# A change to a kernel

A Trainium2 kernel in Tile. Each change is traced through the code before it is run; then its result is given, and at the end why.

## The inputs

From the reference program:

~~~python
D_MODEL = 1024
BATCH = 1
SEQ = 2048
DEPTH = 2
DEC_BATCH = 1
DEC_SEQ = 512
PAST_LEN = 128
N_EVEN = (DEPTH + 1) // 2
N_ODD = DEPTH // 2
A_HEAD_DIM = 128
A_W = D_MODEL // 2
A_HEADS = A_W // A_HEAD_DIM
B_KEY_DIM = 64
B_VAL_DIM = 128
B_HEADS = (D_MODEL // 2) // B_VAL_DIM
B_K_W = B_HEADS * B_KEY_DIM
B_V_W = B_HEADS * B_VAL_DIM
GK_RANK = 16
GLA_GATE_NORM = 16.0
C_HEAD_DIM = 64
C_W = D_MODEL // 2
C_HEADS = C_W // C_HEAD_DIM
C_KV_HEADS = C_HEADS // 4
C_GROUP = C_HEADS // C_KV_HEADS
C_KV_W = C_KV_HEADS * C_HEAD_DIM
WINDOW = 128
ATT_BLOCK = 128
ROPE_THETA = 10000.0
D_HEAD_DIM = 64
D_W = D_MODEL // 2
D_HEADS = D_W // D_HEAD_DIM
W_RANK = 32
A_RANK = 32
RWKV_LN_EPS = 64e-5
CHUNK = 64
ALPHA = (2 * DEPTH) ** 0.25
BETA = (8 * DEPTH) ** -0.25
EV_SIZES = (A_W, A_W, A_W, A_W, A_W, B_K_W, B_K_W, B_V_W, GK_RANK, GK_RANK, B_V_W)
EV_IN = sum(EV_SIZES)
D_SIZES = (D_W, D_W, D_W, W_RANK, W_RANK, A_RANK, D_W)
D_SLAB = sum(D_SIZES)
OD_IN = sum(OD_SIZES)
~~~

The reference program's inputs, by name, type and shape:

~~~text
x_prompt: float32 [1, 2048, 1024]
x_sample: float32 [1, 512, 1024]
c_prompt: float32 [1, 1024]
c_sample: float32 [1, 1024]
ev_w_mod: float32 [1, 1024, 3072]
ev_b_mod: float32 [1, 3072]
ev_w_in: float32 [1, 1024, 4128]
hgrn_lb_logits: float32 [2, 2, 512]
hgrn_norm: float32 [1, 512]
gla_w_gk: float32 [1, 2, 16, 256]
gla_b_gk: float32 [1, 2, 256]
gla_norm: float32 [1, 512]
ev_w_out: float32 [1, 1024, 1024]
ev_ln_g: float32 [1, 1024]
ev_ln_b: float32 [1, 1024]
od_w_mod: float32 [1, 1024, 3072]
od_b_mod: float32 [1, 3072]
od_w_in: float32 [1, 1024, 3424]
swa_sink: float32 [1, 8]
rwkv_mix: float32 [1, 2, 2144]
rwkv_w0: float32 [1, 2, 512]
rwkv_w_w2: float32 [1, 2, 32, 512]
rwkv_a0: float32 [1, 512]
rwkv_a_w2: float32 [1, 32, 512]
rwkv_k_k: float32 [1, 512]
rwkv_k_a: float32 [1, 512]
rwkv_r_k: float32 [1, 512]
rwkv_ln_w: float32 [1, 512]
rwkv_ln_b: float32 [1, 512]
od_w_out: float32 [1, 1024, 1024]
od_ln_g: float32 [1, 1024]
od_ln_b: float32 [1, 1024]
~~~

## The kernel

This version passes the check below. Parts that the changes do not touch are left out, as marked.

~~~python
import math
from contextlib import ExitStack
import numpy as np
import concourse.bass as bass
import concourse.tile as tile
from concourse import mybir
from concourse._compat import with_exitstack
F32 = mybir.dt.float32
F32R = mybir.dt.float32r
I32 = mybir.dt.int32
BF16 = mybir.dt.bfloat16
AF = mybir.ActivationFunctionType
ALU = mybir.AluOpType
PSUM = bass.MemoryType.PSUM
DRAM = bass.MemoryType.DRAM
D = 1024
KT = 8
NB = 512
CH = 128
# ... lines 20 to 32 left out
class Common:
    def __init__(self, ctx, tc, a, seqs):
# ... lines 35 to 39 left out
        for s, (o, n) in enumerate(seqs):
            self.blk_seq += [s] * (n // NB)
        nc = self.nc
        self.const = ctx.enter_context(tc.tile_pool(name="const", bufs=1))
        self.dram = ctx.enter_context(tc.tile_pool(name="dram", bufs=1, space=DRAM))
# ... lines 45 to 48 left out
        self.ident = self.load_const("ident", [128, 128])
        self.ones = self.const.tile([128, 128], F32, name="onesm")
        nc.vector.memset(self.ones, 1.0 / 128.0)
    def add(self, lane, gen):
        self.lanes.setdefault(lane, []).append(gen)
    def tick(self, n=1):
        for _ in range(n):
            for q in list(self.lanes.values()):
                while q:
# ... lines 58 to 62 left out
    def urgent(self, gen, offset):
        while True:
            with self.tc.high_priority(offset):
                try:
                    next(gen)
                except StopIteration:
                    return
            yield
    def drain(self, lane=None):
        while any(self.lanes.get(lane, []) if lane else [x for q in self.lanes.values() for x in q]):
# ... lines 73 to 76 left out
    def pool(self, ctx, name, bufs=1, side=None):
        return ctx.enter_context(self.tc.tile_pool(name=name, bufs=bufs, side=side, reuse_waits="tile"))
# ... lines 79 to 90 left out
    def tt(self, out, a, b, op, eng=None):
        (eng or self.nc.vector).tensor_tensor(out=out, in0=a, in1=b, op=op)
# ... lines 93 to 100 left out
    def mm(self, out, lhsT, rhs, start=True, stop=True):
        self.nc.tensor.matmul(out=out, lhsT=lhsT, rhs=rhs, start=start, stop=stop)
    def tr(self, out, in_):
        n = in_.shape[0]
        self.nc.tensor.transpose(out, in_, self.ident[0:n, 0:n])
# ... lines 106 to 114 left out
    def proj(self, w, h, ticks=1):
        hi, lo, n = w
        hh, hl = h
        ps = self.pp.tile([128, NB], F32, tag="pp", name="pp")
        for k in range(KT):
            if k in (0, 3, 6):
                self.tick(ticks)
            self.mm(ps[0:n], hi[:, k, 0:n], hh[:, k], start=(k == 0), stop=False)
            self.mm(ps[0:n], hi[:, k, 0:n], hl[:, k], start=False, stop=False)
            self.mm(ps[0:n], lo[:, k, 0:n], hh[:, k], start=False, stop=(k == KT - 1))
        return ps
    def mod_init(self):
        nc, a = self.nc, self.a
        S = len(self.seqs)
        c = self.const.tile([128, KT, S], F32, name="cT")
        nc.sync.dma_start(out=c, in_=a["cT"])
        self.cs = self.const.tile([128, KT, S], F32, name="cS")
        self.act(self.cs, c, AF.Sigmoid)
        self.tt(self.cs, c, self.cs, ALU.mult)
        self.mod = [self.const.tile([128, 24, S], F32, name=f"mod{l}") for l in range(2)]
        self.bmT = [self.load_const(f"bmodT{l}", [128, 24]) for l in range(2)]
    def mod_tiles(self, l, w, t0, nt):
        S = len(self.seqs)
        ps = self.pt.tile([128, nt, S], F32, tag="t", name="mps")
        for t in range(nt):
            for k in range(KT):
                self.mm(ps[:, t], w[:, k, t * 128:t * 128 + 128], self.cs[:, k], start=(k == 0), stop=(k == KT - 1))
        self.tt(self.mod[l][:, t0:t0 + nt], ps, self.bmT[l][:, t0:t0 + nt].unsqueeze(2).to_broadcast([128, nt, S]), ALU.add)
# ... lines 143 to 168 left out
    def gate_rows(self, l, pool):
# ... lines 170 to 172 left out
        for s in range(len(self.seqs)):
            g = pool.tile([128, 1024], F32, name=f"gt{s}")
            for hf in range(2):
                ps = self.psum()
                for j in range(4):
                    k = 4 * hf + j
                    dg = pool.tile([128, 128], F32, tag="dg", bufs=2, name="dg")
                    self.ts(dg, self.ident, self.mod[l][:, 16 + k, s:s + 1], None, ALU.mult)
                    self.mm(ps[:, j * 128:(j + 1) * 128], ones, dg)
                self.act(g[:, hf * NB:(hf + 1) * NB], ps, AF.Identity, bias=1.0)
            out.append(g)
        return out
    def out_proj(self, l, o_scr, x_src, emit_tile):
        tc, nc, a = self.tc, self.nc, self.a
        with ExitStack() as ctx:
# ... lines 188 to 205 left out
            for b in range(self.nblk):
# ... lines 207 to 211 left out
                for t in range(4):
                    tok = b * NB + t * 128
                    sl = slice(t * 128, t * 128 + 128)
# ... lines 215 to 218 left out
                    for hf in range(2):
                        cs = slice(hf * NB, hf * NB + NB)
                        ps = self.pp.tile([128, NB], F32, tag="pp", name="pp")
                        for k in range(KT):
                            if k in (0, 4):
                                self.tick()
                            self.mm(ps, oh[:, k, sl], whi[k][:, cs], start=(k == 0), stop=False)
                            self.mm(ps, oh[:, k, sl], wlo[k][:, cs], start=False, stop=False)
                            self.mm(ps, ol[:, k, sl], whi[k][:, cs], start=False, stop=(k == KT - 1))
                        self.tt(y[:, cs], ps, gt[s][:, cs], ALU.mult)
                        self.stt(y[:, cs], xt[:, cs], ALPHA, y[:, cs], ALU.mult, ALU.add)
                        nc.vector.bn_stats(st[:, hf], y[:, cs])
                    self.add("L", self.ln_tail(b, t, y, st, lng, lnb, emit_tile, (wk, sm)))
            self.drain()
    def ln_tail(self, b, t, y, st, lng, lnb, emit_tile, pools):
# ... lines 234 to 241 left out
        h = slice(0, 512)
        g = slice(512, 1024)
# ... lines 244 to 249 left out
class Even(Common):
# ... lines 251 to 258 left out
    def even_layer(self, mk_emit):
# ... lines 260 to 264 left out
        with ExitStack() as ctx:
# ... lines 266 to 269 left out
            self.rp = self.pool(ctx, "rp")
# ... lines 271 to 336 left out
        return self.wk.tile([128, n], dt, tag=tag, bufs=bufs, name=tag)
    def rt(self, tag):
        return self.rp.tile([128, NB], F32, tag=tag, bufs=5 if tag in ("qb", "dS") else 6, name=tag)
    def decay(self, lf, rows, rev, b, bc, cols, nch0):
# ... lines 341 to 350 left out
        self.tt(bc[rows].rearrange("p (c t) -> p c t", t=CH), b3,
                b3[:, :, mid:mid + 1].to_broadcast([bs.shape[0], 4, CH]), ALU.subtract)
        nc.vector.tensor_copy(cols[rows, nch0:nch0 + 4, 0], b3[:, :, mid])
        nc.vector.tensor_copy(cols[rows, nch0:nch0 + 4, 1], bc[rows].rearrange("p (c t) -> p c t", t=CH)[:, :, end])
    def silu_from(self, ps, out, tag="sg"):
# ... lines 356 to 358 left out
    def att(self, kf, qf, kb, qb):
        nc = self.nc
        at = self.wk.tile([128, 4, 128], F32, tag="at", bufs=1, name="at")
        bA, bB = self.abuf
        H = 64
        pa = self.pt.tile([128, 4, 128], F32, tag="t", name="pa")
        pb = self.pt.tile([128, 4, 64], F32, tag="t", name="pb")
        for c in range(4):
# ... lines 367 to 369 left out
            A, B, W = slice(o, o + H), slice(o + H, o + CH), slice(o, o + CH)
            self.mm(pa[0:H, c], kf[:, A], qf[:, W])
            self.mm(pa[H:CH, c], kb[:, B], qb[:, W])
            self.mm(pb[0:H, c], kb[:, A], qb[:, A])
            self.mm(pb[H:CH, c], kf[:, B], qf[:, B])
        mA = self.mask_a[:].bitcast(I32).unsqueeze(1).to_broadcast([128, 4, 64])
        mB = self.mask_b[:].bitcast(I32).unsqueeze(1).to_broadcast([128, 4, 64])
# ... lines 377 to 379 left out
        nc.scalar.copy(at[0:H, :, H:CH], pa[0:H, :, H:CH])
        nc.scalar.copy(at[H:CH, :, 0:H], pa[H:CH, :, 0:H])
# ... lines 382 to 385 left out
    def tok_major(self, src, tag, eng):
        ps = self.psum()
        for c in range(4):
            self.tr(ps[:, c * CH:(c + 1) * CH], src[:, c * CH:(c + 1) * CH])
        t = self.wt(tag)
        (self.nc.scalar.copy if eng == "a" else self.nc.vector.tensor_copy)(t, ps)
        return t
    def post(self, o, col, b):
# ... lines 394 to 399 left out
        ps = self.psum()
        self.mm(ps, self.ones, sq)
        rs = self.wt("sq2")
        self.act(rs, ps, AF.Ln, bias=self.eps6)
# ... lines 404 to 418 left out
    def hgrn(self, h):
        nc, a = self.nc, self.a
        W = [self.w_tile(a["w0"], h * 640 + 128 * j, 128) for j in range(5)]
        nch = self.T // CH
        cols = [self.sm.tile([128, nch, 2], F32, tag=f"cl{d}", name=f"cl{d}") for d in range(2)]
        every = slice(0, 128)
        for s, (o0, n) in enumerate(self.seqs):
            live, state = {}, {"z": None, "done": False}
            b0, b1 = o0 // NB, (o0 + n) // NB
            for b in range(b0, b1):
# ... lines 429 to 431 left out
                E, K, Q = {}, {}, {}
# ... lines 433 to 450 left out
                nc.scalar.copy(vT, ps)
# ... lines 452 to 454 left out
                for d in range(2):
                    Q[d] = self.wt("q0", bufs=2) if d == 0 else qb
                    self.stt(Q[d], q, self.nol[:, d, h:h + 1], E[d], ALU.mult, ALU.mult)
# ... lines 458 to 461 left out
                self.add("P", self.hgrn_block(h, b, c0, K, Q, vT, oT, dSb, cols, state, b == b1 - 1))
            self.add("B", self.hgrn_back(h, b0, b1, live, cols, state))
    def hgrn_block(self, h, b, c0, K, Q, vT, oT, dSb, cols, state, last):
# ... lines 465 to 471 left out
        at = yield from self.att(K[0], Q[0], K[1], Q[1])
        for d in range(2):
            p = self.psum()
            for c in range(4):
                sl = slice(c * CH, c * CH + CH)
                self.mm(p[:, sl], kt[d][:, sl], vtok[:, sl])
            if d == 0:
                dsf = self.wt("dsf")
                nc.scalar.copy(dsf, p)
            else:
                nc.scalar.copy(dSb, p)
            yield
        po = self.po.tile([128, NB], F32, tag="o", name="po")
        for c in range(4):
            sl = slice(c * CH, c * CH + CH)
# ... lines 487 to 496 left out
            self.mm(po[:, sl], vtok[:, sl], at[:, c], start=True, stop=z is None)
            if z is not None:
                self.mm(po[:, sl], st, Q[0][:, sl], start=False, stop=True)
            state["z"] = zn
            yield
        nc.scalar.copy(oT, po)
# ... lines 503 to 505 left out
    def hgrn_back(self, h, b0, b1, live, cols, state):
        nc = self.nc
        while not state["done"]:
            yield
        z = None
        for b in reversed(range(b0, b1)):
# ... lines 512 to 514 left out
            for c in reversed(range(4)):
                cc = b * 4 + c
                sl = slice(c * CH, c * CH + CH)
                em, eg = cols[1][:, cc, 0:1], cols[1][:, cc, 1:2]
                zn = self.wk.tile([128, 128], F32, tag="zb", bufs=2, name="zb")
                if z is not None:
# ... lines 521 to 525 left out
                    self.mm(po[:, sl], st, qb[:, sl])
# ... lines 527 to 529 left out
            w = slice(0, 3 * CH) if lastb else slice(0, NB)
# ... lines 531 to 533 left out
    def gla(self, h):
# ... lines 535 to 538 left out
        W = [self.w_tile(a["w0"], base + 128 * j, 128) for j in range(3)]
        nch = self.T // CH
        cols = self.sm.tile([128, nch, 2], F32, tag="cl0", name="cl0")
        HF = (slice(0, 64), slice(64, 128))
        for s, (o0, n) in enumerate(self.seqs):
            live, state = {}, {"done": False}
            b0, b1 = o0 // NB, (o0 + n) // NB
            for b in range(b0, b1):
# ... lines 547 to 550 left out
                if h == 0:
# ... lines 552 to 554 left out
                    nc.scalar.copy(zl[64:96], zl[0:32])
# ... lines 556 to 560 left out
                nc.scalar.copy(vT, ps)
                pz = self.psum()
                self.mm(pz, self.gw[:, h * 128:h * 128 + 128], zl)
# ... lines 564 to 590 left out
    def gla_block(self, h, k, q, vT, oT, dS, state, last):
# ... lines 592 to 596 left out
        at = yield from self.att(k[0:64], q[0:64], k[64:128], q[64:128])
        p = self.psum()
        for c in range(4):
            sl = slice(c * CH, c * CH + CH)
            self.mm(p[:, sl], kt[:, sl], vtok[:, sl])
        nc.scalar.copy(dS, p)
        yield
        po = self.po.tile([128, NB], F32, tag="o", name="po")
        for c in range(4):
            sl = slice(c * CH, c * CH + CH)
            self.mm(po[:, sl], vtok[:, sl], at[:, c])
        nc.scalar.copy(oT, po)
        if last:
            state["done"] = True
        yield
    def gla_back(self, h, b0, b1, live, cols, state):
        nc = self.nc
        HF = (slice(0, 64), slice(64, 128))
        while not state["done"]:
            yield
        z = [None, None]
        for i in range(4 * (b1 - b0)):
            for d in range(2):
                rows = HF[d]
                c = 4 * b0 + i if d == 0 else 4 * b1 - 1 - i
                zn = self.wk.tile([128, 128], F32, tag=f"zg{d}", bufs=2, name="zg")
                dS = live[c // 4][2].rearrange("p (c v) -> p c v", v=CH)[rows, c % 4]
                em, eg = cols[rows, c, 0:1], cols[rows, c, 1:2]
                if z[d] is None:
                    self.ts(zn[rows], dS, eg, None, ALU.mult)
                    nc.vector.memset(dS, 0.0)
                else:
                    self.stt(zn[rows], z[d][rows], em, dS, ALU.mult, ALU.add)
                    self.ts(zn[rows], zn[rows], eg, None, ALU.mult)
                    self.act(dS, z[d][rows], AF.Copy, scale=em)
                z[d] = zn
            if i % 2:
                yield
        for b in range(b0, b1):
            oT, qd, dS = live[b]
            po = self.po.tile([128, NB], F32, tag="o", name="po")
            for c in range(4):
                sl = slice(c * CH, c * CH + CH)
                self.mm(po[:, sl], dS[:, sl], qd[:, sl])
            self.tt(oT, po, oT, ALU.add)
            yield from self.post(oT, 4 + h, b)
def odd_cols():
    out = []
    for g in range(2):
        out += list(range(256 * g, 256 * g + 256))
        out += list(range(512 + 64 * g, 512 + 64 * g + 64))
        out += list(range(640 + 64 * g, 640 + 64 * g + 64))
        out += list(range(768 + 256 * g, 768 + 256 * g + 256))
    base = 1280
    sw = list(range(64, 128)) + list(range(0, 64))
    for p in range(4):
        for off, perm in ((0, None), (512, None), (1024, sw), (1632, sw)):
            o = base + off + 128 * p
            out += [o + j for j in (perm or range(128))]
    out += list(range(base + 1536, base + 1632))
    return np.array(out)
RC = 64
# ... lines 659 to 664 stand in the diff
        nc = self.nc
        self.x1_scr = self.dram.tile([self.T, 1024], F32, name="x1_scr")
        self.h1_scr = self.dram.tile([self.nblk, 2, 128, KT, NB], F32, name="h1_scr")
        def emit(b, t, y, pools):
            wk, sm = pools
            s = self.blk_seq[b]
            tok = b * NB + t * 128
            nc.sync.dma_start(out=self.x1_scr[tok:tok + 128, :], in_=y)
            h = wk.tile([128, KT, 128], F32, tag="h1", bufs=1, name="h1")
            hh = wk.tile([128, KT, 128], F32R, tag="h1h", bufs=1, name="h1h")
            hl = wk.tile([128, KT, 128], F32R, tag="h1l", bufs=1, name="h1l")
            for hf in range(2):
                ps = self.psum()
                for j in range(4):
                    k = hf * 4 + j
                    self.tr(ps[:, j * 128:(j + 1) * 128], y[:, k * 128:(k + 1) * 128])
                for j in range(4):
                    k = hf * 4 + j
                    sc, sh = self.mod[1][:, 8 + k, s:s + 1], self.mod[1][:, k, s:s + 1]
                    if hf == 0:
                        self.act(h[:, k], ps[:, j * 128:(j + 1) * 128], AF.Identity, bias=sh, scale=sc)
                    else:
                        self.ts(h[:, k], ps[:, j * 128:(j + 1) * 128], sc, sh, ALU.mult, ALU.add)
                yield
            self.act(hh, h, AF.Copy)
            self.tt(hl, h, hh, ALU.subtract, nc.gpsimd)
            ts = slice(t * 128, t * 128 + 128)
            nc.sync.dma_start(out=self.h1_scr[b, 0, :, :, ts], in_=hh[:].bitcast(F32))
            nc.sync.dma_start(out=self.h1_scr[b, 1, :, :, ts], in_=hl[:].bitcast(F32))
            yield
        return emit
    def get_h1(self, b):
        hh = self.hp.tile([128, KT, NB], F32R, tag="hh", name="hh")
        hl = self.hp.tile([128, KT, NB], F32R, tag="hl", name="hl")
        self.nc.sync.dma_start(out=hh[:].bitcast(F32), in_=self.h1_scr[b, 0])
        self.nc.sync.dma_start(out=hl[:].bitcast(F32), in_=self.h1_scr[b, 1])
        return hh, hl
    def rwkv_consts(self):
        nc, a = self.nc, self.a
        self.mixv = self.load_const("mix", [128, 17, 2])
        self.mixc = self.const.tile([128, 17], F32, name="mixc")
        self.tt(self.mixc, self.mixv[:, :, 0], self.mixv[:, :, 1], ALU.add)
        self.ts(self.mixc, self.mixc, -1.0, 1.0, ALU.mult, ALU.add)
        self.rv = self.load_const("rvec", [128, 8, 4])
        self.omka = self.const.tile([128, 4], F32, name="omka")
        self.ts(self.omka, self.rv[:, 4], -1.0, 1.0, ALU.mult, ALU.add)
        self.bones = self.load_const("bones", [128, 128])
        self.swones = self.load_const("swones", [128, 128])
        self.tiny = self.cst("k8ln2", 8.0 * math.log(2.0))
        self.eps64 = self.cst("eps64", 64e-5)
        nb = self.nblk
        self.z_scr = self.dram.tile([4, 2, nb, 128, 8, 256], F32, name="z_scr")
        self.v_scr = self.dram.tile([4, 2, nb, 64, 8, 128], F32, name="v_scr")
        self.g_scr = self.dram.tile([4, nb, 128, NB], F32, name="g_scr")
        self.bv_scr = self.dram.tile([4, nb, 128, NB], F32, name="bv_scr")
        self.l_scr = self.dram.tile([nb, 3, 96, NB], F32, name="l_scr")
        self.aq_scr = self.dram.tile([2, nb, 128, 4, NB], F32, name="aq_scr")
# ... lines 722 to 730 left out
    def layer1_proj(self):
        tc, nc, a = self.tc, self.nc, self.a
        T = self.T
        with ExitStack() as ctx:
            mkp = lambda n, b: ctx.enter_context(tc.tile_pool(name=n, bufs=b, space=PSUM, reuse_waits="tile"))
# ... lines 736 to 741 left out
            cp = self.pool(ctx, "cp1")
            lw = cp.tile([96, 3, 512], F32R, name="lw_s")
# ... lines 744 to 751 left out
            rst = cp.tile([128, 8, 65], BF16, name="rst65")
# ... lines 753 to 756 left out
            for d in range(2):
                t = cp.tile([128, 8, 65], F32, name=f"sf{d}")
# ... lines 759 to 763 left out
            for p, al in passes:
                rj = [] if p is None else ([4] if p == 0 else []) + [1, 0, 2, 3]
                W = {}
# ... lines 767 to 771 left out
                for s, (o0, n) in enumerate(self.seqs):
                    prev = None
                    for b in range(o0 // NB, (o0 + n) // NB):
                        h = self.get_h1(b)
                        z = {}
                        while self.rows_out > 1:
                            self.tick()
                        for j in rj:
# ... lines 780 to 782 left out
                            nc.scalar.copy(t[0:m, 1:NB + 1], ps[0:m])
# ... lines 784 to 789 left out
                        if prev is not None and rj:
                            self.add("R", self.rwkv_rows(p, *prev))
                            self.rows_out += 1
                        prev = (b, z)
                        for g, j in al:
                            while len(self.lanes.get("R", [])) > 3:
# ... lines 796 to 799 left out
                            nc.scalar.copy(x, ps)
                            self.add("R", self.attn_rows(g, b, j, x))
                    if rj:
                        for j, t in prev[1].items():
                            nc.gpsimd.memset(t[:, NB + 1:NB + 2], 0.0)
                        self.add("R", self.rwkv_rows(p, *prev))
                        self.rows_out += 1
            self.drain()
    def attn_rows(self, g, b, j, x):
# ... lines 809 to 819 left out
        sw = self.tmp()
        for r in range(0, m, 32):
            o = r + 32 if r % 64 == 0 else r - 32
            nc.sync.dma_start(out=sw[o:o + 32], in_=x[r:r + 32])
# ... lines 824 to 827 left out
        if j == 2:
            vp = self.psum()
            for c in range(4):
                self.tr(vp[:, c * 128:(c + 1) * 128], x[:, c * 128:(c + 1) * 128])
            vt = self.tmp()
            v4 = vt[:, 0:256].rearrange("p (c j) -> p c j", j=64)
            nc.scalar.copy(v4, vp.rearrange("p (c j) -> p c j", j=128)[:, :, 64:128])
# ... lines 835 to 839 left out
        self.tt(sw[0:m], sw[0:m], sin[0:m], ALU.mult)
        yield
        self.tt(xc[0:m], xc[0:m], sw[0:m], ALU.add)
# ... lines 843 to 847 left out
        for i, t in enumerate((hi, lo)):
# ... lines 849 to 865 left out
        return self.wk.tile([128, n], dt, tag=tag, bufs=bufs, name=tag)
    def tmp(self):
        return self.wk.tile([128, NB], F32, tag="tmp", bufs=TMP1, name="tmp")
    def rwkv_rows(self, p, b, z):
# ... lines 870 to 872 left out
        H0, H1 = slice(0, 64), slice(64, 128)
        if p == 0:
# ... lines 875 to 883 left out
            for j in range(3):
                r = slice(32 * j, 32 * j + 32)
# ... lines 886 to 896 left out
        ps = self.psum()
        self.mm(ps, self.bones, sq)
# ... lines 899 to 904 left out
        for j in range(3):
# ... lines 906 to 908 left out
            self.mm(ps, self.lw[:, j, p * 128:p * 128 + 128], t)
# ... lines 910 to 927 left out
        nc.scalar.copy(X2[H0], km[H0])
        nc.scalar.copy(X1[H1], km[H1])
# ... lines 930 to 934 left out
        ps = self.psum()
        self.mm(ps, self.swones, t)
# ... lines 937 to 942 left out
        for d in range(2):
            db = b if d == 0 else fb
            view = (lambda t: c64(t)) if d == 0 else (lambda t: c64(t)[:, ::-1, ::-1])
            G = self.wk.tile([128, 8, 65], F32, tag="G", bufs=1, name="G")
            fl = lambda t: t[:].rearrange("p c t -> p (c t)")
            nc.vector.tensor_tensor_scan(fl(G), fl(self.rst65), fl(self.sfb[d]), 0.0, ALU.mult, ALU.add)
            e1 = self.wk.tile([128, 8, 65], F32, tag="e1", bufs=1, name="e1")
            self.act(e1, G, AF.Exp, scale=-DEC)
            e2 = self.wk.tile([128, 8, 64], F32, tag="e2", bufs=1, name="e2")
            self.act(e2, G[:, :, 1:65], AF.Exp, scale=DEC)
            vv = v
            if d == 1:
                vv = self.tmp()
                nc.scalar.copy(vv, v[:, ::-1])
            yield
            nc.vector.tensor_copy(self.ecol[:, p, d, db * 8:db * 8 + 8], e1[:, :, 64])
            Z = self.wk.tile([128, 8, 256], F32, tag="Z", bufs=1, name="Z")
            self.tt(Z[:, :, 0:64], view(kk), e1[:, :, 0:64], ALU.mult)
            self.tt(Z[:, :, 64:128], view(r), e1[:, :, 1:65], ALU.mult, nc.gpsimd)
            self.tt(Z[:, :, 128:192], view(X1), e2, ALU.mult)
            self.tt(Z[:, :, 192:256], view(X2), e2, ALU.mult)
            nc.sync.dma_start(out=self.z_scr[p, d, db], in_=Z)
            yield
            vp = self.psum()
            for c in range(4):
                self.tr(vp[:, c * 128:(c + 1) * 128], vv[:, c * 128:(c + 1) * 128])
            vt = self.tmp()
            nc.scalar.copy(vt, vp)
            v4 = vt.rearrange("p (c j) -> p c j", j=128)
            for o in range(2):
                nc.sync.dma_start(out=self.v_scr[p, d, db, :, o::2], in_=v4[64 * o:64 * o + 64])
            yield
        self.rows_out -= 1
    def layer1_core(self):
        tc, nc, a = self.tc, self.nc, self.a
        with ExitStack() as ctx:
            cp = self.pool(ctx, "cp2")
            lp = self.pool(ctx, "lp2")
            self.wk = self.pool(ctx, "wk2", bufs=2)
            self.ap = self.pool(ctx, "ap2", bufs=2)
            mkp = lambda n, b: ctx.enter_context(tc.tile_pool(name=n, bufs=b, space=PSUM, reuse_waits="tile"))
            pg, pr, pT, pc = mkp("pg", 1), mkp("pr", 1), mkp("pT", 2), mkp("pc", 1)
            self.pa = mkp("pa", 2)
            self.pt = pr
            mk = cp.tile([128, 2, 64], F32, name="mk")
            nc.sync.dma_start(out=mk, in_=a["mk"])
            mS = mk[:, 0:1].to_broadcast([128, 4, 64])
            mI = mk[:, 1:2].to_broadcast([128, 4, 64])
            mb = cp.tile([128, 4, 16], F32, name="mkb")
            nc.sync.dma_start(out=mb, in_=a["mkb"])
            M0, M1, MO = (mb[:, i:i + 1].to_broadcast([128, 8, 16]) for i in range(3))
            ME = [mb[:, 3:4, i:i + 1].to_broadcast([128, 8, 16]) for i in range(2)]
            Q = (slice(0, 64), slice(64, 128))
            B1, B2 = (slice(0, 32), slice(64, 96)), (slice(32, 64), slice(96, 128))
            NS = 4
            every = slice(0, 128)
            def zeroed(name, shape, eng):
                t = cp.tile(shape, F32, name=name)
                eng.memset(t, 0.0)
                return t
# ... lines 1003 to 1017 stand in the diff
                    for i in range(n // NB):
# ... lines 1019 to 1107 stand in the diff
                nc.sync.dma_start(out=TC, in_=tms[n % 2][d].rearrange("c p t -> p c t"))
                yield
                small = lambda tag: lp.tile([128, 8, 32], F32, tag=tag, bufs=2, name=tag)
                te, tt, xs = small("TE"), small("TT"), small("XS")
                for i in range(2):
                    self.tt(te[:, :, 16 * i:16 * i + 16], TC, ME[i], ALU.mult)
                nc.vector.transpose(out=tt, in_=te)
                x = pT.tile([128, 8, 32], F32, tag="t", name="px")
                for c in range(8):
                    for g in range(4):
                        q = slice(32 * g, 32 * g + 32)
                        self.mm(x[q, c], LO[q, c], tt[q, c])
                nc.scalar.copy(xs, x)
                yield
                y = pT.tile([128, 8, 32], F32, tag="t", name="py")
                for c in range(8):
                    for g in range(4):
                        q = slice(32 * g, 32 * g + 32)
                        self.mm(y[q, c], xs[q, c], te[q, c])
                self.tt(te, te, y, ALU.add)
# ... lines 1128 to 1134 stand in the diff
                    for i in range(2):
                        self.mm(x[B2[i], c], OF[B1[i], c], tt[B1[i], c])
                xs = small("XS")
                nc.scalar.copy(xs[B2[0]], x[B2[0]])
                nc.vector.tensor_copy(xs[B2[1]], x[B2[1]])
                yield
                y = pT.tile([128, 8, 32], F32, tag="t", name="py")
                for c in range(8):
                    for i in range(2):
                        self.mm(y[B1[i], c], xs[B2[i], c], te[B2[i], c])
                nc.scalar.copy(tl[B1[0], :, B2[0]], y[B1[0]])
                nc.vector.tensor_copy(tl[B1[1], :, B2[1]], y[B1[1]])
                yield
                for hf in range(2):
                    GB, R, rho, sw = data.pop((n, d, hf))
                    t1 = pT.tile([128, 4, 128], F32, tag="t", name="t1")
                    for c in range(4):
                        self.mm(t1[:, c], tl[:, 4 * hf + c], R[:, c])
# ... lines 1153 to 1158 stand in the diff
                        q, o = Q[hd], Q[1 - hd]
                        f = pT.tile([128, 4, 128], F32, tag="t", name="fin")
                        for c in range(4):
                            self.mm(f[:, c], sw[hd][:, c], GB[hd][:, c])
                        self.tt(RX[q, :, 0:64], f[q, :, 0:64], rho[q], ALU.add)
                        self.tt(RX[q, :, 64:128], f[q, :, 64:128],
# ... lines 1165 to 1171 stand in the diff
            rx = {}
            S0 = [None, None]
            ns = [0, 0]
            acc = set()
            acc_scr = self.dram.tile([2, self.nblk, 128, NB], F32, name="acc_scr")
            def chain(n, d):
                p, b, first = steps[n]
                if first:
                    S0[d] = None
                od = self.wk.tile([128, NB], F32, tag=f"od{d}", bufs=1, name="od")
                o4 = od.rearrange("p (c t) -> p c t", t=RC)
                if d == 1:
                    o4 = o4[:, ::-1, ::-1]
                for hf in range(2):
                    while (n, d, hf) not in rx:
                        yield
                    RX, OH = rx.pop((n, d, hf))
                    for c in range(4):
                        k = c % 2
                        if k == 0:
                            po = pc.tile([128, 4, 64], F32, tag=f"c{d}", name="chain")
                            skips = 0
                        ss = SS[d][ns[d] % 2]
                        ns[d] += 1
                        skip = S0[d] is None
                        if not skip:
                            self.mm(po[:, k:3:2 - k], S0[d], RX[:, c].rearrange("p (a b) -> p a b", b=64))
                            self.tt(ss[Q[1], Q[0]], po[Q[1], 2], OH[Q[1], c, 64:128], ALU.add)
                            self.tt(ss[Q[0], Q[1]], po[Q[0], 2], OH[Q[0], c, 64:128], ALU.add)
                        else:
                            nc.vector.tensor_copy(ss[Q[1], Q[0]], OH[Q[1], c, 64:128])
# ... lines 1203 to 1209 stand in the diff
                        gc = b * 8 + 4 * hf + c
                        self.act(s0, tp, AF.Copy, scale=self.ecol[:, p, d, gc:gc + 1])
                        S0[d] = s0
                        yield
# ... lines 1214 to 1219 stand in the diff
                    while len(self.lanes.get("post", [])) > 1:
                        yield
                    o1 = self.wk.tile([128, NB], F32, tag="oacc", bufs=2, name="oacc")
                    nc.sync.dma_start(out=o1, in_=acc_scr[p % 2, nb_])
                    yield
                    yield
                    self.tt(o1, od, o1, ALU.add, nc.gpsimd)
                    self.add("post", self.rwkv_post(p, nb_, o1))
                else:
                    nc.sync.dma_start(out=acc_scr[p % 2, nb_], in_=od)
                    acc.add((p, nb_))
                yield
            self.add("X", self.attention())
            for n in range(N):
# ... lines 1234 to 1241 stand in the diff
        t1 = lambda: self.wk.tile([128, NB], F32, tag="ptmp", bufs=3, name="ptmp")
        ps = self.psum()
        self.mm(ps, self.bmean, o)
        c = t1()
        self.tt(c, o, ps, ALU.subtract)
        sq = t1()
        self.act(sq, c, AF.Square)
        yield
        ps = self.psum()
        self.mm(ps, self.bmean, sq)
        self.act(sq, ps, AF.Ln, bias=self.eps64)
        self.act(sq, sq, AF.Exp, scale=-0.5)
        g = t1()
        nc.sync.dma_start(out=g, in_=self.bv_scr[p, b])
        yield
        yield
        self.tt(c, c, sq, ALU.mult)
        self.ts(c, c, self.rv[:, 6, p:p + 1], self.rv[:, 7, p:p + 1], ALU.mult, ALU.add)
        yield
        self.tt(c, c, g, ALU.add, nc.gpsimd)
        g = t1()
        nc.sync.dma_start(out=g, in_=self.g_scr[p, b])
        yield
        self.tt(c, c, g, ALU.mult, nc.gpsimd)
        yield
        self.out_split(c, 4 + p, b)
        yield
    def attention(self):
        nc, a, ap = self.nc, self.a, self.ap
        msk = ap.tile([128, 384], F32, tag="amask", bufs=1, name="amask")
        nc.sync.dma_start(out=msk, in_=a["amask"])
        snk = ap.tile([128, 8], F32, tag="sink", bufs=1, name="sink")
        nc.sync.dma_start(out=snk, in_=a["sink"])
        nsk = ap.tile([128, 8], F32, tag="nsink", bufs=1, name="nsink")
        self.ts(nsk, snk, -1.0, None, ALU.mult)
        u = 0
        for g in range(2):
            for s, (o0, n) in enumerate(self.seqs):
                for b in range(o0 // NB, (o0 + n) // NB):
                    while self.stepA < 2 * u:
                        yield
                    u += 1
                    yield from self.attend(g, b, o0, o0 + n, msk, snk, nsk)
    def attend(self, g, b, s0, s1, msk, snk, nsk):
        nc, ap = self.nc, self.ap
        w0, w1 = max(b * NB - 128, s0), min(b * NB + NB + 128, s1)
        K = ap.tile([128, 2, 768], F32R, tag="kw", bufs=1, name="kw")
        nc.sync.dma_start(out=K[:, :, 0:w1 - w0].bitcast(F32), in_=self.ak_scr[g, :, :, w0:w1])
        V = ap.tile([128, 6, 64], F32, tag="vw", bufs=1, name="vw")
        nc.sync.dma_start(out=V[:, 0:(w1 - w0) // 128], in_=self.av_scr[g, :, w0 // 128:w1 // 128])
        yield
        for qt in range(4):
            t = b * NB + qt * 128
            k0, k1 = max(t - 128, s0), min(t + 256, s1)
            m0, nk, nt = k0 - (t - 128), k1 - k0, (k1 - k0) // 128
            ts = slice(qt * 128, qt * 128 + 128)
# ... lines 1298 to 1303 left out
            P = []
            yield
            for hd in range(4):
                ps = self.pa.tile([128, 384], F32, tag="s", name="score")
                for i in range(2):
                    self.mm(ps[:, 0:nk], q[:, hd], K[:, i, k0 - w0:k1 - w0], start=(i == 0), stop=(i == 1))
                sp = ap.tile([128, 384], F32, tag="sp", name="sp")
                h = 4 * g + hd
                nc.vector.tensor_tensor_reduce(sp[:, 0:nk], ps[:, 0:nk], msk[:, m0:m0 + nk], -0.125,
                                               nsk[:, h:h + 1], ALU.add, ALU.min, nm[:, hd:hd + 1])
                pr = ap.tile([128, 384], F32, tag="pr", bufs=5, name="pr")
                nc.scalar.activation(out=pr[:, 0:nk], in_=sp[:, 0:nk], func=AF.Exp, bias=nm[:, hd:hd + 1],
                                     scale=-1.0, accum_out=den[:, hd:hd + 1])
                P.append(pr)
                if hd % 2:
# ... lines 1319 to 1326 left out
            for hd in range(4):
                pr = P[hd]
                self.ts(pr[:, 0:nk], pr[:, 0:nk], rd[:, hd:hd + 1], None, ALU.mult)
                pt = self.pa.tile([128, 384], F32, tag="s", name="pt")
                for i in range(nt):
                    self.tr(pt[:, i * 128:(i + 1) * 128], pr[:, i * 128:(i + 1) * 128])
                pT = ap.tile([128, 384], F32, tag="pT", name="pT")
                nc.scalar.copy(pT[:, 0:nk], pt[:, 0:nk])
                yield
                r = slice(64 * (hd % 2), 64 * (hd % 2) + 64)
                for i in range(nt):
                    self.mm(po[r, hd // 2], V[:, (k0 - w0) // 128 + i], pT[:, i * 128:(i + 1) * 128],
# ... lines 1339 to 1345 left out
            for i, t in enumerate((yh, yl)):
# ... lines 1347 to 1362 left out
def prep(inputs, tp=2048, ts=512):
# ... lines 1364 to 1366 left out
    x = np.concatenate([g["x_prompt"][0][:tp], g["x_sample"][0][:ts]], 0)
# ... lines 1368 to 1371 left out
    r["ident"] = np.eye(128, dtype=np.float32)
# ... lines 1373 to 1399 left out
    sw = np.concatenate([np.arange(64, 128), np.arange(64)])
    pr = lambda v: v.reshape(4, 128).T
    ps = lambda v: v.reshape(4, 128)[:, sw].T
    r["rvec"] = f(np.stack([pr(g["rwkv_w0"][0][0]), pr(g["rwkv_w0"][0][1]), pr(g["rwkv_a0"][0]), pr(g["rwkv_k_k"][0]),
                            pr(g["rwkv_k_a"][0]), pr(g["rwkv_r_k"][0]), ps(g["rwkv_ln_w"][0]),
# ... lines 1405 to 1407 left out
    hd = np.arange(128) // 64
    r["bones"] = f((hd[:, None] == hd[None]).astype(np.float32))
    r["swones"] = f((hd[:, None] != hd[None]).astype(np.float32))
# ... lines 1411 to 1424 left out
    wo = g["od_w_out"][0].copy()
    rows = np.arange(1024)
    for p in range(4):
        o = 512 + 128 * p
        rows[o:o + 128] = o + sw
# ... lines 1430 to 1445 left out
~~~

## The check

Each version is built for the chip and then run in the instruction-level simulator with its race detector on. The run must end, and the outputs must be finite and agree with the reference within bounds. A version can fail by a data race, a semaphore race, a deadlock, NaN or inf, wrong values, a read of memory that it has not written, or a refusal by the build. The simulator fills memory that was never written with NaN and refuses most reads of bytes that still belong to an earlier tile. Tile gives a tile its slot at its first write; tiles of one tag take their slots in the order in which the code first writes them, while other ready work may be reordered; a deadlock over slots is found when the kernel is built. The race detector takes semaphore waits and drains, with what follows from them, as order. Queue order serves between TensorE's matmuls and transposes, except in the row-tile case below; on another engine it does not order a compute instruction's write after an earlier compute instruction's read, whatever the distance. It also counts as data races, when nothing orders them, two engines on one PSUM bank and 32-partition quadrant, reads included; two matmuls from different row tiles of one tiling mode into one bank and quadrant; and two Pool instructions in which different Q7 cores both read or both write the same 16 partitions, the cores being counted from each operand's start partition. A wait on an engine's compute instruction covers its earlier compute instructions. Most reads of SBUF or PSUM bytes last written under another tensor's name are refused, padding included.

## Change 1, to the kernel above

~~~diff
--- before.py
+++ after.py
@@ -659,6 +659,7 @@
 TMP1 = 8
 COSB = 1
 PRI = (1000, 3000, 2000)
+INVP = False
 DEC = math.exp(-0.5)
 class Odd(Even):
     def odd_emit(self):
@@ -1003,15 +1004,11 @@
             TL = [zeroed(f"TL{d}", [128, 8, 128], nc.vector) for d in range(2)]
             SS = [[zeroed(f"SS{d}{i}", [128, 128], nc.vector) for i in range(2)] for d in range(2)]
             SW = [[[cp.tile([128, 4, 128], F32, name=f"SW{d}{i}{h}") for h in range(2)] for i in range(NS)] for d in range(2)]
-            def unit_rows(sw):
-                for h in range(2):
-                    nc.gpsimd.tensor_copy(sw[h][Q[h]], self.ident[Q[h]].unsqueeze(1).to_broadcast([64, 4, 128]))
             for i in range(NS):
                 for d in range(2):
                     for h in range(2):
                         o = Q[1 - h]
                         (nc.vector, nc.gpsimd)[h].memset(SW[d][i][h][o, :, Q[h]], 0.0)
-                        nc.scalar.copy(SW[d][i][h][Q[h]], self.ident[Q[h]].unsqueeze(1).to_broadcast([64, 4, 128]))
             steps = []
             for p in range(4):
                 for s, (o0, n) in enumerate(self.seqs):
@@ -1019,89 +1016,90 @@
                         steps.append((p, o0 // NB + i, i == 0))
             N = len(steps)
             data = {}
-            doneA, doneI = [False] * N, [False] * N
-            nT = [0, 0]
+            doneA, doneI = set(), set()
+            INV = nc.gpsimd if INVP else nc.vector
+            nT, nC = [0, 0], [0, 0]
             self.stepA = 0
             lms = [self.dram.tile([2, 8, 128, 16], F32, name=f"lm{i}") for i in range(2)]
             tms = [self.dram.tile([2, 8, 128, 16], F32, name=f"tm{i}") for i in range(2)]
-            def stageA(n):
+            def stageA(n, d):
                 p, b, _ = steps[n]
                 self.stepA = n
-                for d in range(2):
-                    LD = lp.tile([128, 8, 32], F32, tag="LD", bufs=2, name="LD")
-                    OF = lp.tile([128, 8, 32], F32, tag=f"OF{d}", bufs=2, name="OF")
-                    LO = lp.tile([128, 8, 32], F32, tag=f"LO{d}", bufs=2, name="LO")
-                    data[n, d] = (OF, LO)
-                    for hf in range(2):
-                        u = 2 * n + hf
-                        while nT[d] < u - NS + 1:
-                            yield
-                        cs = slice(4 * hf, 4 * hf + 4)
-                        sw = SW[d][u % NS]
-                        GB = [lp.tile([128, 4, 128], F32, tag=f"GB{d}{hd}", bufs=4, name="GB") for hd in range(2)]
-                        R = lp.tile([128, 4, 128], F32, tag=f"R{d}", bufs=4, name="R")
-                        rho = lp.tile([128, 4, 64], F32, tag=f"rho{d}", bufs=4, name="rho")
-                        data[n, d, hf] = (GB, R, rho, sw)
-                        Z = lp.tile([128, 4, 256], F32, tag="Z", bufs=2, name="Zc")
-                        nc.sync.dma_start(out=Z, in_=self.z_scr[p, d, b, :, cs])
-                        nc.sync.dma_start(out=rho, in_=self.z_scr[p, d, b, :, cs, 64:128])
-                        LR = lp.tile([128, 4, 128], F32, tag="LR", bufs=2, name="LR")
-                        for hd in range(2):
-                            o = Q[1 - hd]
-                            nc.sync.dma_start(out=LR[Q[hd], :, Q[hd]], in_=self.z_scr[p, d, b, Q[hd], cs, 0:64])
-                            nc.sync.dma_start(out=sw[hd][o, :, o], in_=self.v_scr[p, d, b, :, cs, o])
+                LD = lp.tile([128, 8, 32], F32, tag="LD", bufs=2, name="LD")
+                OF = lp.tile([128, 8, 32], F32, tag=f"OF{d}", bufs=2, name="OF")
+                LO = lp.tile([128, 8, 32], F32, tag=f"LO{d}", bufs=2, name="LO")
+                data[n, d] = (OF, LO)
+                for hf in range(2):
+                    u = 2 * n + hf
+                    while nT[d] < u - NS + 1:
+                        yield
+                    cs = slice(4 * hf, 4 * hf + 4)
+                    sw = SW[d][u % NS]
+                    GB = [lp.tile([128, 4, 128], F32, tag=f"GB{d}{hd}", bufs=4, name="GB") for hd in range(2)]
+                    R = lp.tile([128, 4, 128], F32, tag=f"R{d}", bufs=4, name="R")
+                    rho = lp.tile([128, 4, 64], F32, tag=f"rho{d}", bufs=4, name="rho")
+                    data[n, d, hf] = (GB, R, rho, sw)
+                    Z = lp.tile([128, 4, 256], F32, tag="Z", bufs=2, name="Zc")
+                    nc.sync.dma_start(out=Z, in_=self.z_scr[p, d, b, :, cs])
+                    nc.sync.dma_start(out=rho, in_=self.z_scr[p, d, b, :, cs, 64:128])
+                    MV = lp.tile([128, 4, 64], F32, tag="MV", bufs=2, name="MV")
+                    for hd in range(2):
+                        o = Q[1 - hd]
+                        nc.sync.dma_start(out=sw[hd][o, :, o], in_=self.v_scr[p, d, b, :, cs, o])
+                    for hd in range(2):
+                        q, o = Q[hd], Q[1 - hd]
+                        ps = pg.tile([128, 4, 128], F32, tag="g", name="gram")
+                        for c in range(4):
+                            self.mm(ps[:, c], Z[q, c, 128:256], Z[q, c, 0:128])
+                        for i, blk in enumerate((B1[hd], B2[hd])):
+                            nc.scalar.copy(LD[blk, cs], ps[blk, :, 32 * i:32 * i + 32])
+                        nc.scalar.copy(OF[B1[hd], cs], ps[B1[hd], :, 32:64])
+                        self.tt(GB[hd][:, :, 0:64], ps[:, :, 64:128], mI, ALU.mult)
+                        self.tt(MV[o], ps[o, :, 0:64], mS[o], ALU.mult)
+                        yield
+                    bk = pr.tile([128, 4, 128], F32, tag="t", name="bk")
+                    for c in range(4):
+                        self.tr(bk[:, c], Z[:, c, 128:256])
+                    for hd in range(2):
+                        nc.scalar.copy(GB[hd][:, :, 64:128], bk[:, :, Q[hd]])
+                    yield
+                    rp = pr.tile([128, 4, 128], F32, tag="t", name="rps")
+                    for c in range(4):
                         for hd in range(2):
                             q, o = Q[hd], Q[1 - hd]
-                            ps = pg.tile([128, 4, 128], F32, tag="g", name="gram")
-                            for c in range(4):
-                                self.mm(ps[:, c], Z[q, c, 128:256], Z[q, c, 0:128])
-                            for i, blk in enumerate((B1[hd], B2[hd])):
-                                nc.scalar.copy(LD[blk, cs], ps[blk, :, 32 * i:32 * i + 32])
-                            nc.scalar.copy(OF[B1[hd], cs], ps[B1[hd], :, 32:64])
-                            self.tt(GB[hd][:, :, 0:64], ps[:, :, 64:128], mI, ALU.mult)
-                            self.tt(LR[o, :, q], ps[o, :, 0:64], mS[o], ALU.mult)
-                            yield
-                        bk = pr.tile([128, 4, 128], F32, tag="t", name="bk")
-                        for c in range(4):
-                            self.tr(bk[:, c], Z[:, c, 128:256])
-                        for hd in range(2):
-                            nc.scalar.copy(GB[hd][:, :, 64:128], bk[:, :, Q[hd]])
-                        yield
-                        rp = pr.tile([128, 4, 128], F32, tag="t", name="rps")
-                        for c in range(4):
-                            for hd in range(2):
-                                self.mm(rp[Q[hd], c], LR[:, c, Q[hd]], sw[hd][:, c])
-                        nc.scalar.copy(R, rp)
-                        yield
-                    LC = lp.tile([128, 8, 16], F32, tag="LC", bufs=2, name="LC")
-                    L1 = lp.tile([128, 8, 16], F32, tag="L1", bufs=1, name="L1")
-                    self.tt(LC, LD[:, :, 0:16], M0, ALU.mult)
-                    self.tt(L1, LD[:, :, 16:32], M1, ALU.mult)
-                    self.tt(LC, LC, L1, ALU.add)
-                    nc.sync.dma_start(out=lms[n % 2][d].rearrange("c p t -> p c t"), in_=LC)
-                    nc.vector.memset(LO[:, :, 0:16], 0.0)
-                    self.tt(LO[:, :, 16:32], LD[:, :, 16:32], MO, ALU.mult)
-                doneA[n] = True
-            def inverse(n):
-                while not doneA[n]:
+                            self.mm(rp[q, c, q], Z[q, c, 0:64], self.ident[q, q])
+                            self.mm(rp[q, c, o], MV[o, c], sw[hd][o, c, o])
+                    nc.scalar.copy(R, rp)
                     yield
-                A = self.wk.tile([128, 16, 16], F32, tag="A", bufs=2, name="A")
-                nc.sync.dma_start(out=A, in_=lms[n % 2].rearrange("d c (g s) t -> (d c g) s t", s=16))
+                LC = lp.tile([128, 8, 16], F32, tag="LC", bufs=2, name="LC")
+                L1 = lp.tile([128, 8, 16], F32, tag="L1", bufs=1, name="L1")
+                self.tt(LC, LD[:, :, 0:16], M0, ALU.mult)
+                self.tt(L1, LD[:, :, 16:32], M1, ALU.mult)
+                self.tt(LC, LC, L1, ALU.add)
+                nc.sync.dma_start(out=lms[n % 2][d].rearrange("c p t -> p c t"), in_=LC)
+                nc.vector.memset(LO[:, :, 0:16], 0.0)
+                self.tt(LO[:, :, 16:32], LD[:, :, 16:32], MO, ALU.mult)
+                doneA.add((n, d))
+            def inverse(n, d):
+                while (n, d) not in doneA:
+                    yield
+                A = self.wk.tile([64, 16, 16], F32, tag=f"A{d}", bufs=2, name="A")
+                nc.sync.dma_start(out=A, in_=lms[n % 2][d].rearrange("c (g s) t -> (c g) s t", s=16))
                 yield
-                tp = self.wk.tile([128, 64], F32, tag="tp", bufs=1, name="tp")
+                tp = self.wk.tile([64, 64], F32, tag=f"tp{d}", bufs=1, name="tp")
                 for j in range(14, 0, -1):
                     w = 15 - j
                     t3 = tp[:, 0:j * w].rearrange("p (a b) -> p a b", b=w)
-                    self.tt(t3, A[:, 0:j, j:j + 1].to_broadcast([128, j, w]),
-                            A[:, j:j + 1, j + 1:16].to_broadcast([128, j, w]), ALU.mult)
-                    self.tt(A[:, 0:j, j + 1:16], A[:, 0:j, j + 1:16], t3, ALU.add)
+                    self.tt(t3, A[:, 0:j, j:j + 1].to_broadcast([64, j, w]),
+                            A[:, j:j + 1, j + 1:16].to_broadcast([64, j, w]), ALU.mult, INV)
+                    self.tt(A[:, 0:j, j + 1:16], A[:, 0:j, j + 1:16], t3, ALU.add, INV)
                     if j % 5 == 0:
                         yield
-                nc.vector.memset(A[:].rearrange("p a b -> p (a b)")[:, 0:256:17], 1.0)
-                nc.sync.dma_start(out=tms[n % 2].rearrange("d c (g s) t -> (d c g) s t", s=16), in_=A)
-                doneI[n] = True
+                INV.memset(A[:].rearrange("p a b -> p (a b)")[:, 0:256:17], 1.0)
+                nc.sync.dma_start(out=tms[n % 2][d].rearrange("c (g s) t -> (c g) s t", s=16), in_=A)
+                doneI.add((n, d))
             def stageT(n, d):
-                while not doneI[n]:
+                while (n, d) not in doneI:
                     yield
                 tl, (OF, LO) = TL[d], data.pop((n, d))
                 TC = lp.tile([128, 8, 16], F32, tag="TC", bufs=2, name="TC")
@@ -1128,7 +1126,7 @@
                 for i in range(2):
                     nc.vector.transpose(out=tt[B1[i]], in_=te[B1[i]])
                     nc.scalar.copy(tl[B2[i], :, B2[i]], te[B2[i]])
-                    nc.gpsimd.tensor_copy(tl[B1[i], :, B1[i]], te[B1[i]])
+                    nc.vector.tensor_copy(tl[B1[i], :, B1[i]], te[B1[i]])
                 yield
                 x = pT.tile([128, 8, 32], F32, tag="t", name="px")
                 for c in range(8):
@@ -1153,6 +1151,8 @@
                     nc.scalar.copy(sw[0][Q[0]], t1[Q[0]])
                     nc.scalar.copy(sw[1][Q[1]], t1[Q[1]])
                     yield
+                    while nC[d] < nT[d] - 1:
+                        yield
                     RX = self.wk.tile([128, 4, 128], F32, tag=f"RX{d}", bufs=2, name="RX")
                     OH = self.wk.tile([128, 4, 128], F32, tag=f"OH{d}", bufs=2, name="OH")
                     for hd in range(2):
@@ -1165,7 +1165,6 @@
                                 self.ident[q, q].unsqueeze(1).to_broadcast([64, 4, 64]), ALU.add)
                         nc.scalar.copy(OH[o], f[o])
                         if hd == 1:
-                            unit_rows(sw)
                             rx[n, d, hf] = (RX, OH)
                             nT[d] += 1
                         yield
@@ -1203,7 +1202,6 @@
                             nc.vector.tensor_copy(ss[Q[0], Q[1]], OH[Q[0], c, 64:128])
                             nc.vector.tensor_copy(o4[:, 0], OH[:, 0, 0:64])
                             skips = 1
-                        yield
                         tp = po[:, 2:4].rearrange("p a b -> p (a b)")
                         self.tr(tp, ss)
                         s0 = self.wk.tile([128, 128], F32, tag=f"S0{d}", bufs=2, name="S0")
@@ -1214,6 +1212,7 @@
                         if k == 1:
                             self.tt(o4[:, 4 * hf + c - 1 + skips:4 * hf + c + 1], po[:, skips:2],
                                     OH[:, c - 1 + skips:c + 1, 0:64], ALU.add)
+                    nC[d] += 1
                 nb_ = b if d == 0 else self.flip(b)
                 if (p, nb_) in acc:
                     acc.remove((p, nb_))
@@ -1234,8 +1233,8 @@
                 for d in range(2):
                     self.add(f"T{d}", self.urgent(stageT(n, d), PRI[0]))
                     self.add(f"C{d}", self.urgent(chain(n, d), PRI[1]))
-                self.add("A", stageA(n))
-                self.add("I", self.urgent(inverse(n), PRI[2]))
+                    self.add(f"A{d}", stageA(n, d))
+                    self.add(f"I{d}", self.urgent(inverse(n, d), PRI[2]))
             self.drain()
     def rwkv_post(self, p, b, o):
         nc = self.nc
~~~

### Trace

1. The diff, hunk by hunk.
- Constants: `INVP = False`, so `INV` is `nc.vector`.
- SW setup: `unit_rows` and the identity copy into `SW[d][i][h][Q[h]]` are removed; the memset of `[o, :, Q[h]]` stays.
- `doneA`, `doneI` become sets; new counter `nC`.
- `stageA(n, d)` runs per direction; `LR` is replaced by `MV` [128,4,64]; the `rp` matmuls (pool `pr`, tag "t", bufs 1) become two K=64 matmuls per (c, hd). Tags LD, Z, MV, LC, L1, "g", "t" are now shared by lanes A0 and A1.
- `inverse(n, d)`: `A{d}` [64,16,16], `tp{d}` [64,64], on `lms[n%2][d]`, `tms[n%2][d]`.
- stageT: one `tl` copy moves from GpSimd to VectorE; new wait on `nC[d]`; `unit_rows(sw)` is dropped.
- chain: one `yield` before the transpose is removed; `nC[d] += 1` per half.
- Lanes A0, A1, I0, I1 replace A, I.

2. Does anything read the SW rows that lost their identity fill? `sw[hd]` has rows `q` and rows `o`. Rows `o`: columns `Q[h]` come from the memset, columns `o` from `dma_start(out=sw[hd][o, :, o], ...)`. Rows `q`: the new `rp` matmul reads only `sw[hd][o, c, o]`. The full read is `self.mm(f[:, c], sw[hd][:, c], GB[hd][:, c])` in stageT, preceded in the same `hf` trip by `nc.scalar.copy(sw[0][Q[0]], t1[Q[0]])` and `nc.scalar.copy(sw[1][Q[1]], t1[Q[1]])`, each [64,4,128]. Every byte is written first, for u = 0 as for the last u.

3. Values of `rp`. Before: `rp[q, c] = LR[:, c, q].T @ sw[hd][:, c]`, with `LR[q, :, q]` = z columns 0:64, `LR[o, :, q]` = masked gram, `sw` rows `q` = `ident[q]`, rows `o` = zero in columns `q` and V in columns `o`. So columns `q` hold `Z[q, c, 0:64].T @ ident[q, q]` and columns `o` hold `gram.T @ V`. The new lines compute exactly these two blocks. `MV[o]` is written for both `hd`, [64,4,64] each, so `MV[o, c]` is written before it is read. Shapes: lhsT [64,64], rhs [64,64], out [64,64]; both operands start on the same partition. Each matmul has `start=True, stop=True` on its own columns; per the Trainium skill, "PSUM — Partial Sum Buffer", `first_mm` clears bits and leaves data, so earlier blocks survive. The arithmetic matches.

4. Banks, quadrants and row tiles of `rp`. The tile is 4×128 fp32 = 2048 B per partition, one bank. The row tile comes from the start partition of lhsT and rhs, the column tile from the output's start partition. Trip c = 0:
- hd = 0, first: `self.mm(rp[q, c, q], Z[q, c, 0:64], self.ident[q, q])`: operands at partition 0, output partitions 0–63 (quadrants 0, 1), columns 0–63.
- hd = 0, second: `self.mm(rp[q, c, o], MV[o, c], sw[hd][o, c, o])`: operands at partition 64, output partitions 0–63, columns 64–127.
- hd = 1, first: operands at 64, output partitions 64–127, columns 64–127.
- hd = 1, second: operands at 0, output partitions 64–127, columns 0–63.
Trips c = 1, 2, 3 repeat this at byte offsets 512, 1024, 1536 of the same bank. All sixteen are K = 64, M = 64: one tiling mode. Within each `hd` the two neighbours come from row tiles 0 and 64 and write the same bank and the same two quadrants.

5. Does anything order the pair? They write disjoint columns and read different tensors, so no data dependency joins them, and no `yield`, wait or other instruction stands between the two lines. Tile gives these two TensorE instructions queue order only, and the check does not accept queue order across row tiles of one tiling mode in one bank and quadrant. Could a semaphore wait on the second matmul cover the first? The second waits for `MV` (VectorE, written after the gram matmuls) and for the `sw` DMA; both producers are independent of the first `rp` matmul, so neither follows from it. The same PSUM page records that such writes raise a collision error at four or more fp32 columns per matmul; these have 64. The old line, `self.mm(rp[Q[hd], c], LR[:, c, Q[hd]], sw[hd][:, c])`, used K = 128 from partition 0 and had a single row tile. The check names this pattern a data race, and it arises at n = 0, hf = 0, c = 0.

6. Shared tags across lanes A0 and A1: a slot deadlock at build? Both lanes run the same code and yield at the same points.
- "g", bufs 1: each `ps` is written and fully read before its `yield`.
- "t" in `pr`, bufs 1: `bk` and `rp` are each written and copied out within one segment.
- Z, MV, bufs 2: one live tile per lane per `hf`; the readers (`bk`, `rp`) are traced before that lane asks again. Order of first writes: Z(A0,0), Z(A1,0), Z(A0,1); the third needs the release of one of the first two, and the readers of both come earlier in the trace.
- LD, bufs 2: one per lane, live until the tail. One lane could stall in `while nT[d] < u - NS + 1` at hf = 1 while the other starts two further steps; T0 and T1 advance on symmetric conditions, so that lead is unlikely.
- LC, L1: written and read in the tail with no `yield`.
Part of the body of `tick` and the definition of `self.psum()` are left out. No cycle shows in the printed lines.

7. The `nC` wait. RX and OH have two slots per `d`. For halves u = 0, 1, `nT[d]` is 0, 1 and `nC[d] < nT[d] - 1` is false. For u = 2 it needs `nC[d] >= 1`: chain has traced all of half 0, which needed only `rx[0, d, 0]`, already stored. At the last u it needs half u − 2 done. stageA at u needs `nT[d] >= u - 3`, from earlier halves only. The tracing loop ends.

8. `inverse`. `lms[..][d]` is [8,128,16]; `(c g)` = 8×8 = 64 partitions of [16,16], matching `A`. `tp` needs j·w at most 7×8 = 56 of 64 columns. Both SBUF inputs of each `tt` start at partition 0. stageA(n, d) writes the slice before `doneA.add((n, d))`, and stageT reads `tms[n % 2][d]` after `doneI.add((n, d))`. Reuse of `lms[0][d]` at n + 2: stageA needs `nT[d] >= 2n + 2` at hf = 1 (u = 2n + 5), so stageT(n) and hence inverse(n) are already traced. That gate closes the overwrite.

9. Remaining places. The moved copy `nc.vector.tensor_copy(tl[B1[i], :, B1[i]], te[B1[i]])` has one SBUF input and a separate destination tensor, legal on VectorE. The removed `yield` in chain only shortens the gap; the transpose depends on `ss`, whose writers read `po`. SBUF growth is small: `MV` is half of `LR`, while `A{d}` and `tp{d}` add about 2.3 KiB. PSUM pools keep 1+1+2+2+2 = 8 banks.

10. Weighing. Values, first writes and counters close. A slot deadlock among the shared tags is possible but not shown. The paired `rp` matmuls from row tiles 0 and 64 into one bank and quadrant are unordered on every schedule and occur in the first stageA half. The forecast is that the kernel builds and the race detector reports a PSUM bank conflict between those two matmuls.

Verdict before the run: it fails with a data race (chance of passing: 9 in 100).

### Result

The version failed with a data race.

~~~text
PsumBankConflict: PSUM bank conflict (core 0): PE WRITE(rps_21519) and the earlier PE WRITE(rps_21519) both use PSUM bank 1, partitions 0-31, and nothing orders them: the earlier instruction is PE instruction #10765 and engine PE is only synchronized with PE instructions through #10760. PSUM collision: two Tensor Engine matmuls from different row tiles (stationary operands at SBUF partitions 0 and 64, tiling mode 64x64) write the same PSUM bank quadrant (partitions 0-63 and 0-63) without ordering. The PE array runs different row tiles of one tiling mode concurrently; on trn2 this is NRT error 1004 (PSUM_COLLISION) at 4 or more fp32 columns per matmul and silently wrong sums at 1-2 columns.
Prior Instruction I-21520 :  PE Matmult wait:S[Activation_49]>=2001 out=[dt.float32@rps_21519_set:[[512, 64], [1, 64]]] in=[dt.float32@c_ident_65_set:[[128, 64], [1, 64]], dt.float32@Zc_21411_set:[[1024, 64], [1, 64]]] start_tensor_calc=True stop_tensor_calc=True tile_size=(64, 64) tile_position=(0, 0) 
Current Instruction I-21521 :  PE Matmult wait:S[DMAHW1_49]>=2256 out=[dt.float32@rps_21519_set+64:[[512, 64], [1, 64]]] in=[dt.float32@SW000_21356_set+32832:[[512, 64], [1, 64]], dt.float32@MV_21414_set+16384:[[256, 64], [1, 64]]] start_tensor_calc=True stop_tensor_calc=True tile_size=(64, 64) tile_position=(64, 0) 
~~~

## Trying a fix

Steps 4 and 5 found it: I-21520 and I-21521 are the two `rp` matmuls of hd = 0, c = 0, at tile positions (0, 0) and (64, 0), in PSUM bank 1. A repair must keep the row tiles in separate `pr` tiles, since all eight banks are taken.

~~~diff
--- before.py
+++ after.py
@@ -1064,11 +1064,11 @@
                         nc.scalar.copy(GB[hd][:, :, 64:128], bk[:, :, Q[hd]])
                     yield
-                    rp = pr.tile([128, 4, 128], F32, tag="t", name="rps")
-                    for c in range(4):
-                        for hd in range(2):
-                            q, o = Q[hd], Q[1 - hd]
-                            self.mm(rp[q, c, q], Z[q, c, 0:64], self.ident[q, q])
-                            self.mm(rp[q, c, o], MV[o, c], sw[hd][o, c, o])
-                    nc.scalar.copy(R, rp)
+                    for hd in range(2):
+                        q, o = Q[hd], Q[1 - hd]
+                        rp = pr.tile([128, 4, 64], F32, tag="t", name="rps")
+                        for c in range(4):
+                            self.mm(rp[q, c], Z[q, c, 0:64], self.ident[q, q])
+                            self.mm(rp[o, c], MV[q, c], sw[1 - hd][q, c, q])
+                        nc.scalar.copy(R[:, :, q], rp)
                     yield
                 LC = lp.tile([128, 8, 16], F32, tag="LC", bufs=2, name="LC")
~~~

Each `rp` tile now takes products of one row tile only, and they are exactly columns `q` of `R`. With one slot in `pr`, the second tile's first matmul waits for the copy of the first, which waits for its matmuls. No bank is added and no `yield` separates write from copy. The risk left is a fault the first one hid: a race in the new lanes. A pass is likelier. Chance of passing: 75 in 100.

The patched version passed the check.

The pass bears out steps 4 and 5 and shows no second fault in the simulator; the patched version was not run on a chip. The patch cures the fault: each `rp` tile gets one row tile's products, and since both tiles use the one slot of `pr`, the second group waits for the copy of the first. The two groups no longer run together in that bank, and `R` takes two copies. "A repair must keep the row tiles in separate `pr` tiles" is too strong: one row tile at K = 128 would also do.

## Why change 1 failed

The deciding rule stands in the check and in the Trainium skill, "PSUM — Partial Sum Buffer": matmuls from different row tiles of one tiling mode must not write one bank and quadrant unordered; here they do so at disjoint columns. At 64 fp32 columns each, a chip would be harmed too (not run). The original line was protected by K = 128 in `LR[:, c, Q[hd]]`: one row tile, for which queue order serves.

The trace in hindsight. Steps 4 and 5 decided it.

One clause of step 9 is false: "`ss`, whose writers read `po`". In the `skip` branch the writers are copies that read only `OH`. This had no effect on the forecast.

Step 6 rested on the left-out body of `tick` and on a guess ("that lead is unlikely"). The failing version built, which settles the slot deadlock. The trace named no second fault. The patched version keeps the shared tags, the `nC` wait and the split `inverse`, and passed with them in the simulator.

To carry over. When a K = 128 matmul is split into K = 64 matmuls, list each one's operand start partition beside its output bank and quadrants. Two from different row tiles of one tiling mode into one bank and quadrant can collide even on disjoint columns unless a wait or an explicit drain orders them.
